# A change to a kernel

A Trainium2 kernel in raw Bass for eight cores. Each change is traced through the code before it is run; then its result is given, and at the end why.

## The inputs

From the reference program:

~~~python
D_MODEL = 1024
BATCH = 16
SEQ = 256
DEPTH = 4
DEC_BATCH = 4
DEC_SEQ = 1024
PAST_LEN = 256
GRID_W = 64
Q_BLOCK = 128
HA = 4
DA = 64
HB = 8
KVB = 2
DB = 64
HC = 8
DC = 64
NA_ROWS = 8
NA_COLS = 16
D_FF = 4 * D_MODEL
N_BRANCH = 3
ROPE_BASE = 10000.0
EPS = 1e-6
NEG = -1e30
QA = 2 * HA * DA
KA = 2 * HA * DA
VA = HA * 2 * DA
QB = HB * DB
KB = KVB * DB
VB = KVB * DB
QC = HC * DC
KC = HC * DC
VC = HC * DC
D_IN = QA + KA + VA + QB + KB + VB + QC + KC + VC + N_BRANCH * D_MODEL
SPLIT_IDX = (QA, QA + KA, QA + KA + VA, QA + KA + VA + QB, QA + KA + VA + QB + KB,
             QA + KA + VA + QB + KB + VB, QA + KA + VA + QB + KB + VB + QC,
             QA + KA + VA + QB + KB + VB + QC + KC, QA + KA + VA + QB + KB + VB + QC + KC + VC)
OUT_A = HA * 2 * DA
OUT_B = HB * DB
OUT_C = HC * DC
def setup_inputs(seed: int = 0) -> dict:
    key = jax.random.key(seed)
    ks = jax.random.split(key, 32)
    f32 = jnp.float32
    def nrm(k, shape, scale):
        return jax.random.normal(k, shape, f32) * scale
    L = PAST_LEN
    return {
        "x_prompt": nrm(ks[0], (BATCH, SEQ, D_MODEL), 1.0),
        "x_sample": nrm(ks[1], (DEC_BATCH, DEC_SEQ, D_MODEL), 1.0),
        "c": nrm(ks[2], (DEC_BATCH, D_MODEL), 1.0),
        "cache_a_k": nrm(ks[3], (DEC_BATCH, DEPTH, L, 2 * HA, DA), 1.0),
        "cache_a_v": nrm(ks[4], (DEC_BATCH, DEPTH, L, HA, 2 * DA), 1.0),
        "cache_b_k": nrm(ks[5], (DEC_BATCH, DEPTH, L, KVB, DB), 1.0),
        "cache_b_v": nrm(ks[6], (DEC_BATCH, DEPTH, L, KVB, DB), 1.0),
        "cache_c_k": nrm(ks[7], (DEC_BATCH, DEPTH, L, HC, DC), 1.0),
        "cache_c_v": nrm(ks[8], (DEC_BATCH, DEPTH, L, HC, DC), 1.0),
        "c_ctx": nrm(ks[9], (D_MODEL,), 1.0),
        "w_mod": nrm(ks[10], (DEPTH, D_MODEL, 6 * D_MODEL), D_MODEL ** -0.5),
        "b_mod": nrm(ks[11], (DEPTH, 6 * D_MODEL), 0.02),
        "g_norm1": 1.0 + nrm(ks[12], (DEPTH, D_MODEL), 0.1),
        "g_norm2": 1.0 + nrm(ks[13], (DEPTH, D_MODEL), 0.1),
        "w_in": nrm(ks[14], (DEPTH, D_MODEL, D_IN), D_MODEL ** -0.5),
        "b_gate": nrm(ks[15], (DEPTH, N_BRANCH * D_MODEL), 0.02),
        "lambda_qk": nrm(ks[16], (DEPTH, 4, DA), 0.1),
        "g_subln": 1.0 + nrm(ks[17], (DEPTH, 2 * DA), 0.1),
        "g_qnorm": 1.0 + nrm(ks[18], (DEPTH, DB), 0.1),
        "g_knorm": 1.0 + nrm(ks[19], (DEPTH, DB), 0.1),
        "rel_bias": nrm(ks[20], (DEPTH, HC, 2 * NA_ROWS - 1, 2 * NA_COLS - 1), 0.1),
        "w_branch_a": nrm(ks[21], (DEPTH, OUT_A, D_MODEL), OUT_A ** -0.5),
        "w_branch_b": nrm(ks[22], (DEPTH, OUT_B, D_MODEL), OUT_B ** -0.5),
        "w_branch_c": nrm(ks[23], (DEPTH, OUT_C, D_MODEL), OUT_C ** -0.5),
        "w_out": nrm(ks[24], (DEPTH, D_MODEL, D_MODEL), D_MODEL ** -0.5),
        "w_ff1": nrm(ks[25], (DEPTH, D_MODEL, D_FF), D_MODEL ** -0.5),
        "w_ff2": nrm(ks[26], (DEPTH, D_FF, D_MODEL), D_FF ** -0.5),
        "g_final": 1.0 + nrm(ks[27], (D_MODEL,), 0.1),
    }
~~~

## The kernel

This version passes the check below. Parts that the changes do not touch are left out, as marked.

~~~python
# ... lines 1 to 3 stand in the diff
import numpy as np
import concourse.bass as bass
import concourse.mybir as mybir
from concourse.bass_utils import run_bass_kernel_spmd
F32 = mybir.dt.float32
BF16 = mybir.dt.bfloat16
AF = mybir.ActivationFunctionType
ALU = mybir.AluOpType
AX = mybir.AxisListType
D = 1024
T = 1024
DEPTH = 4
# ... lines 16 to 24 left out
_SM = {}
_off = 0
for _n, _w in (("cvec", 8), ("bmod", 4 * 48), ("gn1", 32), ("gn2", 32), ("gfin", 8), ("bgate", 4 * 24),
               ("gsub", 4), ("gq", 4), ("gk", 4), ("mb", 20)):
    _SM[_n] = (_off, _w)
    _off += _w
# ... lines 31 to 41 stand in the diff
        self.sem = es.enter_context(nc.semaphore(name))
        self.known = known.get(name, {})
        self.count = 0
        self.table = {}
    def done(self, *key):
        self.count += 1
        self.table[key] = self.count
        return 1
    def at(self, *key):
        return self.known[key] if self.known else 1
# ... lines 52 to 60 left out
PROJ = proj_items()
ROPES = [t for t in PROJ["AB"] if t[1] != "v"]
# ... lines 63 to 125 left out
def attention_steps(mix):
# ... lines 127 to 131 left out
    for g, (j, qp) in enumerate(units):
# ... lines 133 to 136 left out
        for hq in range(2):
            qs = 2 * qp + hq
            for ks in sorted({kt // 2 for kt in C_KT[qs]}) if mix == "C" else own:
                todo.append((((2 * ks + 1, hq * 256, 256, 0), (2 * ks, hq * 256, 256, 256)), ks * 4 + qs))
        for i, (parts, col) in enumerate(todo):
            steps.append(Step(mix, j, qp, parts, col, i == 0, i == len(todo) - 1, g))
# ... lines 143 to 152 stand in the diff
    nc = bass.Bass("TRN2", target_bir_lowering=False)
    es = ExitStack()
    with es:
        def din(name, shape):
            return nc.dram_tensor(name, list(shape), F32, kind="ExternalInput").ap()
# ... lines 158 to 160 left out
        sm_d = din("smalls", [128, NSM])
        lqb_d = din("lqb", [128, 1024])
        cos_d = din("cosT", [128, T])
        sin_d = din("sinT", [128, T])
# ... lines 165 to 171 stand in the diff
        wkvb_d = din("w_kvb", [DEPTH, 128, 2048])
        wgb_d = din("w_gb", [DEPTH, 12, 128, 3072])
        wo_d = din("w_o", [DEPTH, 2, 128, 4096])
        wff1_d = din("w_ff1", [DEPTH, 8, 128, 4096])
# ... lines 176 to 179 left out
        def sb(name, shape, dt):
            return es.enter_context(nc.sbuf_tensor(name, list(shape), dt))
        xT = sb("xT_s", [128, 8, T], F32)
        hT = sb("hT_s", [128, 8, T], BF16)
        arena = sb("arena", [128, 32 * 1024], BF16)
# ... lines 185 to 190 left out
        ones = sb("ones", [128, 128], BF16)
# ... lines 192 to 198 left out
        tf = sb("tf", [128, 8, 512], F32)
# ... lines 200 to 202 left out
        pring = sb("pring", [128, NP, 2, 512], BF16)
        stage = sb("stage", [128, NSTG, 512], F32)
        rcb = sb("rcb", [128, 512], F32)
        Onb = sb("onb", [128, 2, 512], F32)
        dfb = sb("dfb", [128, 2, 512], F32)
        ps = es.enter_context(nc.psum_tensor("psall", [128, 8, 512], F32))
        def tally(name):
            t = Tally(es, nc, name, known)
            tallies.append(t)
            names.append(name)
            return t
# ... lines 214 to 218 left out
        PVD = tally("values_done")
# ... lines 220 to 222 left out
        LND = tally("ln_done")
# ... lines 224 to 229 left out
        RCP = tally("recip_done")
        ACS = tally("act_start")
        EVD = tally("dve_evicted")
        T2D = tally("rot_read")
        FIN = tally("dve_tile_done")
        XND = tally("xnorm_done")
        AND = tally("attn_dve")
        YRD = tally("y_done")
        CKD = tally("c_tile_done")
# ... lines 239 to 244 stand in the diff
        s_sm, s_cos, s_sin, s_lq, s_perm, s_ident = [dsem(n) for n in ("ld_sm", "ld_cos", "ld_sin", "ld_lq", "ld_perm",
                                                                     "ld_ident")]
        s_x = [dsem(f"ld_x{k}") for k in range(8)]
        s_ck = {m: dsem(f"ld_ck{m}") for m in MIXES}
# ... lines 249 to 251 left out
        def QT(mix, j, c0, c1):
            o = (QBOFF if mix == "B" else QOFF) + j * 1024
            return arena[:, o + c0:o + c1]
        def KT(mix, j, c0, c1):
# ... lines 256 to 266 stand in the diff
            return arena[:, c * 1024 + c0: c * 1024 + c1]
        def smc(name, a, b=None):
            o, _ = _SM[name]
            return sm[:, o + a: o + (a + 1 if b is None else b)]
        def bank(name):
            return ps[:, DENSE_NO[name] % 4, :]
# ... lines 273 to 283 left out
        def stage_of(name):
            return stage[:, stage_no[name] % NSTG, :]
# ... lines 286 to 292 left out
        def wait_evicted(pe, prev):
            if prev[0] in "GF" or (prev[0] == "P" and prev[2:4] == ("A", "v") and prev[4] >= 4):
                pe.wait_ge(EVA.sem, EVA.at(*prev))
            else:
                pe.wait_ge(EVD.sem, EVD.at(*prev))
# ... lines 298 to 300 left out
        def pe_mod(pe, l, b, bk=7):
            wait_weights(pe, ("mod", l, b))
            wv = wpart(("mod", l, b), 0, 8, 512)
# ... lines 304 to 309 left out
        def pe_square(pe, l, w, n):
            k, h = norm_order(l, w)[n]
            pe.wait_ge(SQD.sem, SQD.at("N", l, w, n))
            pe.matmul(nbank(h), ones[:, :], sqb[:, n % 4, :], start=k == 0, stop=k == 7).then_inc(
                AUX.sem, AUX.done("sq", l, w, n))
        def pe_rotate(pe, l, t):
            r = ROPES.index(t)
            name = ("P", l) + t
            if t[0] == "B":
# ... lines 319 to 321 left out
                if b >= 2:
                    pe.wait_ge(LND.sem, LND.at("P", l, *bs[b - 2]))
                pe.matmul(ps[:, 6 + b % 2, :], bones[:, :], sqb[:, b % 2, :], start=True, stop=True).then_inc(
                    AUX.sem, AUX.done("bn", *name))
            pe.wait_ge(TMP.sem, TMP.at(*name))
            if r >= 2:
                pe.wait_ge(T2D.sem, T2D.at("P", l, *ROPES[r - 2]))
            pe.matmul(ps[:, 4 + r % 2, :], permb[:, :], tmpb[:, r % 2, :], start=True, stop=True).then_inc(
                AUX.sem, AUX.done("pm", *name))
        def pe_proj(pe, l):
            seen = set()
            for i, t in enumerate(PROJ["AB"]):
                mix, dst, j, h = t
# ... lines 335 to 340 left out
                wv = wpart(b, 0, 8, 256 if b[0] == "kv" else 512)
                if dst == "v" and mix == "A":
                    for k in range(8):
                        pe.wait_ge(HTD.sem, HTD.at(l, 0, k, j // 4))
                        mm = pe.matmul(bank(name), hT[:, k, j * 128:(j + 1) * 128], wv[:, k, :], start=k == 0,
                                       stop=k == 7)
                elif dst == "v":
                    for x in range(4):
                        for k in range(8):
                            mm = pe.matmul(bank(name)[:, x * 128:(x + 1) * 128],
                                           hT[:, k, (4 * j + x) * 128:(4 * j + x + 1) * 128], wv[:, k, 128:256],
                                           start=k == 0, stop=k == 7)
                else:
                    for k in range(8):
                        mm = pe.matmul(bank(name), wv[:, k, j * 128:(j + 1) * 128], hT[:, k, h * 512:(h + 1) * 512],
                                       start=k == 0, stop=k == 7)
                mm.then_inc(MMD.sem, MMD.done(*name))
                if i == 0 and l:
# ... lines 359 to 364 stand in the diff
                b = (dst, l, "C")
# ... lines 366 to 380 stand in the diff
        def pe_scores(pe, l, ip):
            st = STEPS[ip]
            if ip >= 2:
                pe.wait_ge(EXP.sem, EXP.at(l, ip - 2))
# ... lines 385 to 392 left out
            if cbias:
                k1, q0, _, _ = st.parts[0]
                c0, ub = EC_AT[(st.qp, q0 // 256)]
                u0 = c0 + (6 - 2 * k1 + 8 * st.qp - ub) * 64 + q0
# ... lines 397 to 403 stand in the diff
                stop = not cbias or o + n == 512
                for x in range(2):
                    p = slice(64 * x, 64 * x + 64)
                    i = pe.matmul(ps[:, 2 * (ip % 2) + x, o:o + n],
# ... lines 408 to 411 left out
        def wait_values(pe, l, st):
            if st.mix == "A":
                if st.g >= 1:
                    pe.wait_ge(AND.sem, AND.at("c", l, st.g - 1))
# ... lines 416 to 433 stand in the diff
            if st.first:
                wait_values(pe, l, st)
# ... lines 436 to 456 stand in the diff
            pe.wait_ge(SQD.sem, SQD.at("sub", l, g))
            for x in range(2):
                i = pe.matmul(ps[64 * x:64 * x + 64, 7, :], ones[:, 0:64], sqb[:, g // 2 % 2 * 2 + x, :], start=True,
                              stop=True)
# ... lines 461 to 465 left out
        def pe_attention(pe, l):
            for ip in range(N_STEPS + LAG):
                if ip == 0:
                    pe.wait_ge(FIN.sem, FIN.at("P", l, "A", "q", 3, 1))
                    pe.wait_ge(KRD.sem, KRD.at("P", l, "A", "k", 3, 1))
                    pe.wait_ge(s_ck["A"], 16 * (l + 1))
                elif ip == B_FIRST:
                    pe.wait_ge(FIN.sem, FIN.at("P", l, "B", "q", 3, 1))
                    pe.wait_ge(KRD.sem, KRD.at("P", l, "B", "k", 0, 1))
                    pe.wait_ge(s_ck["B"], 16 * (l + 1))
                elif ip == C_FIRST:
                    pe.wait_ge(CKD.sem, CKD.at("P", l, "C", "q", 3, 1))
                    pe.wait_ge(s_ck["C"], 16 * (l + 1))
                if ip < N_STEPS:
                    pe_scores(pe, l, ip)
                if ip == LAG:
# ... lines 482 to 499 stand in the diff
                if c % 2 == 0 and h == 0:
                    wait_weights(pe, b)
                gv = wpart(b, 0, 8, 256)
                bv = wpart(b, 2048, 4, 256)
# ... lines 504 to 510 left out
                if (c, h, br) == (0, 0, 2):
                    pe.wait_ge(AND.sem, AND.at("o", l, "C", 7))
# ... lines 513 to 515 left out
                i.then_inc(MMD.sem, MMD.done("B", l, c, h, br))
        def pe_wo(pe, l):
            for n, (c, h) in enumerate(OORD):
# ... lines 519 to 521 left out
                wv = wpart(b, 0, 8, 512)
# ... lines 523 to 531 left out
        def pe_ffn(pe, l):
            for n, (j, h) in enumerate(FORD):
# ... lines 534 to 536 left out
                wv = wpart(b, 0, 8, 512)
# ... lines 538 to 551 left out
            for n, (c, h) in enumerate(EORD):
                if h == 0:
                    wait_weights(pe, ("e", l, c))
                wv = wpart(("e", l, c), 0, 32, 128)
# ... lines 556 to 594 left out
        def act_rstd(act, l, w, h):
            r = rstd[:, h * 512:(h + 1) * 512]
            act.wait_ge(AUX.sem, AUX.at("sq", l, w, norm_order(l, w).index((7, h))))
            act.activation(out=r, in_=nbank(h), func=AF.Ln, bias=epsc[:, 0:1], scale=1.0 / D).then_inc(
                LND.sem, LND.done("N", l, w, h))
            act.wait_ge(LND.sem, LND.at("N", l, w, h))
# ... lines 601 to 609 left out
        def wait_stage(eng, name):
            i = stage_no[name]
            if i >= NSTG:
                eng.wait_ge(s_st[i % NSTG], 16 * (i // NSTG))
                prev = stage_names[i - NSTG]
                if prev[1] == "C":
                    eng.wait_ge(CKD.sem, CKD.at("P", *prev))
                elif prev[2] == "k":
                    eng.wait_ge(KRD.sem, KRD.at("P", *prev))
        def act_tile(act, l, t):
            mix, dst, j, h = t
            name = ("P", l) + t
            act.wait_ge(MMD.sem, MMD.at(*name))
            if dst == "v":
                wait_stage(act, (l,) + t)
                act.activation(out=stage_of((l,) + t), in_=bank(name), func=AF.Identity).then_inc(
                    STA.sem, STA.done(*name))
                if mix == "A" and j >= 4:
                    act.activation(out=Vt("A", j, 0, 512), in_=bank(name), func=AF.Identity).then_inc(
# ... lines 629 to 631 left out
            if mix == "B":
                bs = [x for x in ROPES if x[0] == "B"]
                b = bs.index(t)
                if b >= 2:
                    act.wait_ge(AUX.sem, AUX.at("bn", "P", l, *bs[b - 2]))
                act.activation(out=sqb[:, b % 2, :], in_=bank(name), func=AF.Square).then_inc(SQD.sem, SQD.done(*name))
            if r >= 2:
                act.wait_ge(AUX.sem, AUX.at("pm", "P", l, *ROPES[r - 2]))
            act.activation(out=tmpb[:, r % 2, :], in_=bank(name), func=AF.Identity,
                           scale=1.0 if mix == "A" else smc("gq" if dst == "q" else "gk", l)).then_inc(
                TMP.sem, TMP.done(*name))
        def act_tile_rstd(act, l, t):
# ... lines 644 to 647 left out
            act.activation(out=tf[:, s + 1, :], in_=ps[:, 6 + b % 2, :], func=AF.Ln, bias=epsc[:, 0:1],
                           scale=1.0 / 64).then_inc(LND.sem, LND.done(*name))
            act.wait_ge(LND.sem, LND.at(*name))
            act.activation(out=tf[:, s + 1, :], in_=tf[:, s + 1, :], func=AF.Exp, scale=-0.5).then_inc(
                RSD.sem, RSD.done(*name))
        def act_tile_keys(act, l, t):
            mix, _, j, h = t
            name = ("P", l) + t
            act.wait_ge(FIN.sem, FIN.at(*name))
            act.activation(out=KT(mix, j, h * 512, (h + 1) * 512), in_=stage_of((l,) + t), func=AF.Identity).then_inc(
# ... lines 658 to 671 left out
        def act_exp(act, l, ip):
            act.wait_ge(SCD.sem, SCD.at(l, ip))
            if ip >= NP:
                act.wait_ge(PVD.sem, PVD.at(l, ip - NP))
            act.activation(out=pring[:, ip % NP, :, :], in_=ps[:, 2 * (ip % 2):2 * (ip % 2) + 2, :], func=AF.Exp,
                           bias=smc("mb", STEPS[ip].col), scale=0.125).then_inc(EXP.sem, EXP.done(l, ip))
# ... lines 678 to 689 stand in the diff
            act.wait_ge(AND.sem, AND.at("d", l, g))
            s = g // 2 % 2 * 2
            act.activation(out=sqb[:, s:s + 2, :], in_=dfb[:, :, :], func=AF.Square).then_inc(
                SQD.sem, SQD.done("sub", l, g))
        def act_subln(act, l, g):
            act.wait_ge(AUX.sem, AUX.at("sub", l, g))
            act.activation(out=ps[:, 7, :], in_=ps[:, 7, :], func=AF.Ln, bias=epsc[:, 0:1],
                           scale=1.0 / 128).then_inc(LND.sem, LND.done("sub", l, g))
            act.wait_ge(LND.sem, LND.at("sub", l, g))
# ... lines 699 to 709 stand in the diff
                    act_subln(act, l, subln_due(ip, 10))
        def act_merge(act, l):
            order = merge_order()
            for n, t in enumerate(order):
                c, _, br = t
                act.wait_ge(MMD.sem, MMD.at("G", l, *t))
                if n >= 4:
                    if order[n - 4][2] == 0:
                        act.wait_ge(EVD.sem, EVD.at("B", l, *order[n - 4]))
# ... lines 719 to 730 left out
        def act_relu(act, l, n):
# ... lines 732 to 734 left out
            act.activation(out=tf[:, 4 + n % 4, :], in_=bank(("F", l) + FORD[n]), func=AF.Relu).then_inc(
# ... lines 736 to 754 left out
        def scalar_program(act):
# ... lines 756 to 758 left out
            for l in range(DEPTH):
                act.wait_ge(DVS.sem, DVS.at("sum", l))
                act.activation(out=tf[:, 2, 130:132], in_=tf[:, 2, 128:130], func=AF.Exp).then_inc(
# ... lines 762 to 776 left out
        def dve_start(dve):
# ... lines 778 to 784 left out
            dve.tensor_scalar(out=identb[:, :], in0=identb[:, :], scalar1=8.0, scalar2=None, op0=ALU.mult).then_inc(
# ... lines 786 to 790 left out
            for l in range(DEPTH):
# ... lines 792 to 794 left out
                dve.tensor_tensor(out=lsm[:, 64:128], in0=lqv[:, b0 + 128:b0 + 192], in1=lqv[:, b0 + 192:b0 + 256],
                                  op=ALU.mult).then_inc(DVS.sem, DVS.done("prod", l))
# ... lines 797 to 805 left out
                dve.tensor_scalar(out=gsl[:, l:l + 1], in0=smc("gsub", l), scalar1=1.0 - lam_init, scalar2=None,
                                  op0=ALU.mult).then_inc(DVS.sem, DVS.done("gsl", l))
            dve.wait_ge(DVS.sem, DVS.at("gsl", DEPTH - 1))
        def dve_mod(dve, l, part):
            par = l % 2
            c0, c1 = (0, 16) if part == 0 else (16, 48)
# ... lines 812 to 816 left out
            dve.scalar_tensor_tensor(out=modA[:, par, part * 8:part * 8 + 8],
                                     in0=mT[:, par, part * 24 + 8:part * 24 + 16], scalar=1.0,
                                     in1=smc(g, l * 8, l * 8 + 8), op0=ALU.add, op1=ALU.mult).then_inc(
                MTD.sem, MTD.done(l, name))
        def dve_mod_block(dve, b):
# ... lines 822 to 825 left out
            if b == 11:
                dve.wait_ge(MTD.sem, MTD.at(0, "block", 11))
                dve.scalar_tensor_tensor(out=modA[:, 0, 8:16], in0=mT[:, 0, 32:40], scalar=1.0, in1=smc("gn2", 0, 8),
                                         op0=ALU.add, op1=ALU.mult).then_inc(MTD.sem, MTD.done(0, "a2"))
        def dve_xnorm(dve, l, w, k, h):
# ... lines 831 to 834 left out
            dve.tensor_tensor(out=tf[:, k % 4, :], in0=xT[:, k, h * 512:(h + 1) * 512],
                              in1=rstd[:, h * 512:(h + 1) * 512], op=ALU.mult).then_inc(XND.sem, XND.done(l, w, k, h))
        def dve_tile(dve, l, t):
            mix, dst, j, h = t
            name = ("P", l) + t
            c0, c1 = h * 512, (h + 1) * 512
            if dst == "v":
# ... lines 842 to 849 stand in the diff
                if mix == "A":
                    i = dve.tensor_tensor(out=o, in0=bank(name), in1=cosT[:, c0:c1], op=ALU.mult)
                else:
                    i = dve.scalar_tensor_tensor(out=o, in0=bank(name), scalar=smc("gq" if dst == "q" else "gk", l),
                                                 in1=cosT[:, c0:c1], op0=ALU.mult, op1=ALU.mult)
                i.then_inc(EVD.sem, EVD.done(*name))
        def dve_tile_out(dve, l, t):
            mix, dst, j, h = t
# ... lines 858 to 861 left out
        def dve_tile_rotated(dve, l, t):
            name = ("P", l) + t
            mix, _, _, h = t
# ... lines 865 to 867 left out
            dve.tensor_tensor(out=b, in0=ps[:, 4 + r % 2, :], in1=sinT[:, h * 512:(h + 1) * 512], op=ALU.mult).then_inc(
                T2D.sem, T2D.done(*name))
            dve.wait_ge(T2D.sem, T2D.at(*name))
            if mix == "A":
                dve.tensor_tensor(out=dve_tile_out(dve, l, t), in0=a, in1=b, op=ALU.add).then_inc(
                    FIN.sem, FIN.done(*name))
            else:
                dve.tensor_tensor(out=a, in0=a, in1=b, op=ALU.add).then_inc(T2D.sem, T2D.done("sum", *name))
        def dve_tile_scaled(dve, l, t):
# ... lines 877 to 880 left out
            dve.tensor_tensor(out=dve_tile_out(dve, l, t), in0=tf[:, s + 2, :], in1=tf[:, s + 1, :],
                              op=ALU.mult).then_inc(FIN.sem, FIN.done(*name))
# ... lines 883 to 896 left out
                        dve_xnorm(dve, l, 0, k, 1)
        def dve_c_tile(dve, l, t):
            _, dst, j, h = t
            name = ("P", l) + t
# ... lines 901 to 930 stand in the diff
                        i = dve.tensor_tensor(out=Onb[p, x, :], in0=Onb[p, x, :], in1=r, op=ALU.mult)
                    else:
                        i = dve.scalar_tensor_tensor(out=dfb[p, x, :], in0=dfb[p, x, :], scalar=neglam[p, l:l + 1],
                                                     in1=r, op0=ALU.mult, op1=ALU.mult)
            i.then_inc(AND.sem, AND.done("o", l, "A", g))
            if g % 2 == 1:
# ... lines 937 to 942 stand in the diff
            for x in range(2):
                for y in range(2):
                    p = slice(64 * y, 64 * y + 64)
                    i = dve.scalar_tensor_tensor(out=OT(2 * hp + x, qp * 512, (qp + 1) * 512)[p, :], in0=dfb[p, x, :],
                                                 scalar=gsl[p, l:l + 1], in1=ps[64 * x:64 * x + 64, 7, :], op0=ALU.mult,
# ... lines 948 to 960 stand in the diff
            for n, t in enumerate(merge_order()):
                c, h, br = t
                acc = tf[:, 4 + c % 2 * 2 + h, :]
                gate = tf[:, n % 4, :]
                dve.wait_ge(EVA.sem, EVA.at("G", l, *t))
                dve.wait_ge(MMD.sem, MMD.at("B", l, *t))
                dve.tensor_tensor(out=acc if br == 0 else gate, in0=bank(("B", l) + t), in1=gate, op=ALU.mult).then_inc(
                    EVD.sem, EVD.done("B", l, *t))
                if br == 0:
                    continue
                dve.wait_ge(EVD.sem, EVD.at("B", l, *t))
# ... lines 972 to 977 left out
        def dve_residual(dve, l, kind, c, h):
# ... lines 979 to 981 left out
            dve.scalar_tensor_tensor(out=xs, in0=bank((kind, l, c, h)), scalar=mT[:, l % 2, col + c:col + c + 1], in1=xs,
                                     op0=ALU.mult, op1=ALU.add).then_inc(EVD.sem, EVD.done(kind, l, c, h))
# ... lines 984 to 990 left out
        def dve_hidden(dve, l, n):
            j, h = FORD[n]
            dve.wait_ge(EVA.sem, EVA.at("F", l, j, h))
            dve.tensor_tensor(out=arena[:, j * 1024 + h * 512:j * 1024 + (h + 1) * 512], in0=tf[:, 4 + n % 4, :],
                              in1=tf[:, 4 + n % 4, :], op=ALU.mult).then_inc(HRD.sem, HRD.done("F", l, j, h))
        def dve_y(dve, k, h):
# ... lines 997 to 999 left out
            dve.scalar_tensor_tensor(out=stage_of(("y", k, h)), in0=xT[:, k, h * 512:(h + 1) * 512],
                                     scalar=smc("gfin", k), in1=rstd[:, h * 512:(h + 1) * 512], op0=ALU.mult,
                                     op1=ALU.mult).then_inc(FIN.sem, FIN.done("y", k, h))
# ... lines 1003 to 1037 left out
        def pool_weights(pool, b):
# ... lines 1039 to 1056 left out
                src = wo_d[l, b[2]]
            elif kind == "f":
                src = wff1_d[l, b[2]]
            else:
                src = wff2_d[l, b[2]]
# ... lines 1062 to 1070 stand in the diff
            dst = arena[:, o:o + nj * 1280].rearrange("p (j n) -> p j n", j=nj)[:, :, 1024:1280]
# ... lines 1072 to 1085 stand in the diff
            pool.dma_start(out=identb[:, :], in_=ident_d[:, :]).then_inc(s_ident, 16)
            for b, _ in WBLK:
                pool_weights(pool, b)
# ... lines 1089 to 1099 stand in the diff
        def sync_program(sp):
            sp.dma_start(out=sm[:, :], in_=sm_d[:, :]).then_inc(s_sm, 16)
            sp.dma_start(out=tf[:, 0:2, :].rearrange("p a b -> p (a b)"), in_=lqb_d[:, :]).then_inc(s_lq, 16)
            for k in range(8):
                sp.dma_start(out=xT[:, k, :], in_=xT_d[k * 128:(k + 1) * 128, :]).then_inc(s_x[k], 16)
            sp.dma_start(out=cosT[:, :], in_=cos_d[:, :]).then_inc(s_cos, 16)
            sp.dma_start(out=sinT[:, :], in_=sin_d[:, :]).then_inc(s_sin, 16)
            for l in range(DEPTH):
                for t in PROJ["AB"] + PROJ["C"]:
                    mix, dst, j, h = t
                    row, _, vn = CTXW[mix]
# ... lines 1111 to 1113 left out
                    if mix == "C":
                        sp.wait_ge(EVD.sem, EVD.at(*name))
                    elif dst == "k":
                        sp.wait_ge(FIN.sem, FIN.at(*name))
# ... lines 1118 to 1120 left out
                    if dst == "k":
                        sp.dma_start(out=nkT_d[l, row + j * 128:row + (j + 1) * 128, h * 512:(h + 1) * 512],
                                     in_=stage_of((l,) + t)).then_inc(s_done, 16)
                    elif mix == "B":
                        sp.dma_start(out=nv_d[l, j * 512:(j + 1) * 512, row:row + vn].rearrange("(t p) c -> p t c", p=128),
                                     in_=stage_of((l,) + t).rearrange("p (t c) -> p t c", t=4)).then_inc(s_done, 16)
                    else:
                        sp.dma_start(out=nv_d[l, j * 128:(j + 1) * 128, row:row + vn],
                                     in_=stage_of((l,) + t)).then_inc(s_done, 16)
            for h in range(2):
                for k in range(8):
                    sp.wait_ge(FIN.sem, FIN.at("y", k, h))
                    sp.dma_start(out=yT_d[k * 128:(k + 1) * 128, h * 512:(h + 1) * 512],
                                 in_=stage_of(("y", k, h))).then_inc(s_st[stage_no[("y", k, h)] % NSTG], 16)
# ... lines 1135 to 1143 left out
def build_program():
    _, counted = build({})
# ... lines 1146 to 1148 left out
GRID_W = 64
ROPE_BASE = 10000.0
def _rope_tables():
    nf = 16
    t = np.arange(T)
    row = (t // GRID_W).astype(np.float32)
# ... lines 1155 to 1172 left out
def _rbx_table(rel_bias):
# ... lines 1174 to 1182 left out
    c0 = np.clip(cq - 8, 0, 48)
# ... lines 1184 to 1193 left out
def _prep(inputs):
    f = lambda a: np.ascontiguousarray(np.asarray(a, dtype=np.float32))
    I = {k: f(v) for k, v in inputs.items()}
# ... lines 1197 to 1230 left out
    w_gb = [np.concatenate([tiles(wi[:, :, C_G + br * 1024:C_G + (br + 1) * 1024], 256), tiles(I[n], 256)], axis=3)
            for br, n in enumerate(("w_branch_a", "w_branch_b", "w_branch_c"))]
    w_gb = np.ascontiguousarray(np.stack(w_gb, axis=2).reshape(DEPTH, 12, 128, 3072))
    shared = dict(lqb=lqb, perm=perm, ident=np.eye(128, dtype=np.float32), w_mod=tiles(I["w_mod"], 512), w_qkv=w_qkv,
# ... lines 1235 to 1241 stand in the diff
        m = dict(shared)
        if c < 4:
            b = c
            m["xT"] = np.ascontiguousarray(I["x_sample"][b].T)
            put(sm, "cvec", I["c"][b].reshape(8, 128).T)
            put(sm, "mb", mb_s)
# ... lines 1248 to 1256 stand in the diff
            m["xT"] = np.ascontiguousarray(I["x_prompt"][4 * j:4 * j + 4].reshape(T, D).T)
            put(sm, "cvec", I["c_ctx"].reshape(8, 128).T)
            put(sm, "mb", mb_p)
            m["ckT"], m["cv"] = zck, zcv
# ... lines 1261 to 1293 left out
~~~

## The check

Each version is built for the chip and then run in the instruction-level simulator with its race detector on. The run must end, and the outputs must be finite and agree with the reference within bounds. A version can fail by a data race, a semaphore race, a deadlock, NaN or inf, wrong values, a read of memory that it has not written, or a refusal by the build. The simulator fills memory that was never written with NaN and refuses most reads of bytes that still belong to an earlier tile.

## Change 1, to the kernel above

~~~diff
--- before.py
+++ after.py
@@ -1,3 +1,4 @@
+import itertools
 import math
 from collections import namedtuple
 from contextlib import ExitStack
@@ -31,11 +32,13 @@
 NSM = _off
 C_KT = {0: [0, 1, 2, 3], 1: [0, 1, 2, 3, 4, 5], 2: [2, 3, 4, 5, 6, 7], 3: [4, 5, 6, 7]}
 QOFF, KOFF, VOFF, OOFF, EOFF = 0, 4096, 9216, 14336, 26624
-QBOFF, KBOFF, VBOFF = OOFF + 8192, EOFF + 3072, EOFF + 4352
+QBOFF, KBOFF, VBOFF = OOFF + 8192, EOFF, EOFF + 1280
+VCOFF = [VOFF + 768 * kt for kt in range(6)] + [EOFF + 3200, EOFF + 3968]
 EC_AT = {(0, 0): (0, 0), (0, 1): (640, 0), (1, 0): (0, 0), (1, 1): (896, 4)}
 NP = 5
 LAG = 3
 CTXW = {"A": (0, 4, 512), "B": (512, 1, 128), "C": (640, 4, 512)}
+CTXV = {"A": (0, 512), "B": (512, 192), "C": (704, 768)}
 MIXES = ("A", "B", "C")
 class Tally:
     def __init__(self, es, nc, name, known):
@@ -143,10 +146,14 @@
     return steps
 STEPS = attention_steps("A") + attention_steps("B") + attention_steps("C")
 B_FIRST, C_FIRST, N_STEPS = 80, 160, len(STEPS)
-FILL_FROM = B_FIRST + 13
+FILL_FROM = B_FIRST + 4
 FILL = {}
-for _n in range(8 * len(PROJ["C"])):
-    FILL.setdefault(FILL_FROM + _n // 3, []).append((PROJ["C"][_n // 8], _n % 8))
+_n = 0
+for _i, _w in enumerate(list(itertools.accumulate(2 if STEPS[_ip - LAG].first else 1 for _ip in range(FILL_FROM, C_FIRST)))):
+    while _n * (C_FIRST - FILL_FROM + 7) < _w * 8 * len(PROJ["C"]):
+        FILL.setdefault(FILL_FROM + _i, []).append((PROJ["C"][_n // 8], _n % 8))
+        _n += 1
+assert _n == 8 * len(PROJ["C"])
 TILE_ENDS = {i: [t for t, k in f if k == 7] for i, f in FILL.items()}
 MOD_AT = {10 * g + 6: 4 + g for g in range(8)}
 def build(known):
@@ -165,7 +172,7 @@
         perm_d = din("perm", [128, 128])
         ident_d = din("ident", [128, 128])
         ckT_d = din("ckT", [DEPTH, 1152, 256])
-        cv_d = din("cv", [DEPTH, 256, 1152])
+        cv_d = din("cv", [DEPTH, 256, 1472])
         rbx_d = din("rbx", [DEPTH, 8, 128, 3072])
         wmod_d = din("w_mod", [DEPTH, 12, 128, 4096])
         wqkv_d = din("w_qkv", [DEPTH, 7, 128, 4096])
@@ -239,6 +246,7 @@
         HRD = tally("hid_done")
         MTD = tally("mod_done")
         DVS = tally("dve_start")
+        ONE = tally("ones_done")
         def dsem(name):
             return es.enter_context(nc.semaphore(name))
         w_a = [dsem(f"weights_a{i}") for i in range(NSLOT)]
@@ -256,11 +264,19 @@
             o = (KBOFF if mix == "B" else KOFF) + j * 1280
             return arena[:, o + c0:o + c1]
         def Vt(mix, kt, c0, c1):
-            o = VBOFF + kt * 128 if mix == "B" else VOFF + kt * 512
+            if mix == "C" and kt >= 8:
+                return dfb[:, :, :].rearrange("p a b -> p (a b)").bitcast(BF16)[:, kt % 8 * 768 + c0:kt % 8 * 768 + c1]
+            o = VOFF + kt * 512 if mix == "A" else VBOFF + kt * 192 if mix == "B" else VCOFF[kt]
             return arena[:, o + c0:o + c1]
-        def ECt(g, x, c0, c1):
-            o = EOFF + g % 2 * 3072 + x * 1536
-            return arena[:, o + c0:o + c1]
+        def Vpairs(mix, kt, n):
+            v = Vt(mix, kt, 0, 1)
+            return bass.AP(v.tensor, v.offset, [list(v.ap[0]), [192, n], [128, 2], [1, 64]])
+        def Vones(mix, kt, n):
+            v = Vt(mix, kt, 64, 65)
+            return bass.AP(v.tensor, v.offset, [list(v.ap[0]), [192, n], [1, 64]])
+        def ECt(g, c0, c1):
+            t = tf[:, g % 2 * 3:g % 2 * 3 + 3, :].rearrange("p a b -> p (a b)").bitcast(BF16)
+            return t[:, c0:c1]
         def OT(c, c0, c1):
             return arena[:, OOFF + c * 1024 + c0: OOFF + c * 1024 + c1]
         def YT(c, c0, c1):
@@ -359,6 +375,8 @@
                     pe_square(pe, l, 0, 15)
                 if i and PROJ["AB"][i - 1][1] != "v":
                     pe_rotate(pe, l, PROJ["AB"][i - 1])
+        def c_bank(t):
+            return ps[:, 6 + PROJ["C"].index(t) % 2, :]
         def pe_fill(pe, l, ip):
             for t, k in FILL.get(ip, []):
                 _, dst, j, h = t
@@ -366,15 +384,17 @@
                 if k == 0:
                     wait_weights(pe, b)
                     i = PROJ["C"].index(t)
-                    if i:
-                        pe.wait_ge(EVD.sem, EVD.at("P", l, *PROJ["C"][i - 1]))
+                    if i >= 2:
+                        pe.wait_ge(EVD.sem, EVD.at("P", l, *PROJ["C"][i - 2]))
+                    elif i:
+                        pe.wait_ge(AND.sem, AND.at("s", l, "A", 7))
                     else:
-                        pe.wait_ge(AND.sem, AND.at("s", l, "A", 7))
+                        pe.wait_ge(AND.sem, AND.at("o", l, "A", 6))
                 wv = wpart(b, 0, 8, 512)
                 if dst == "v":
-                    mm = pe.matmul(ps[:, 7, :], hT[:, k, j * 128:(j + 1) * 128], wv[:, k, :], start=k == 0, stop=k == 7)
+                    mm = pe.matmul(c_bank(t), hT[:, k, j * 128:(j + 1) * 128], wv[:, k, :], start=k == 0, stop=k == 7)
                 else:
-                    mm = pe.matmul(ps[:, 7, :], wv[:, k, j * 128:(j + 1) * 128], hT[:, k, h * 512:(h + 1) * 512],
+                    mm = pe.matmul(c_bank(t), wv[:, k, j * 128:(j + 1) * 128], hT[:, k, h * 512:(h + 1) * 512],
                                    start=k == 0, stop=k == 7)
                 if k == 7:
                     mm.then_inc(MMD.sem, MMD.done("P", l, *t))
@@ -397,7 +417,7 @@
                 if (ip - C_FIRST) % 7 == 2:
                     pe.wait_ge(s_ec[st.g % 2], 16 * (4 * l + st.g // 2 + 1))
                 for x in range(2):
-                    t = ECt(st.g, x, u0, u0 + 128)
+                    t = ECt(st.g, x * 1536 + u0, x * 1536 + u0 + 128)
                     b = bass.AP(t.tensor, t.offset, [list(t.ap[0]), [128, 2], [1, 256]])
                     pe.matmul(ps[:, 2 * (ip % 2) + x, :], identb[:, :], b, start=True, stop=False)
             for kt, q0, n, o in st.parts:
@@ -416,18 +436,19 @@
                 if st.g >= 2:
                     pe.wait_ge(AND.sem, AND.at("s" if st.g % 2 else "o", l, "A", st.g - 2))
             elif st.mix == "B":
-                if st.g == 0:
-                    pe.wait_ge(AND.sem, AND.at("c", l, 7))
-                else:
-                    pe.wait_ge(LND.sem, LND.at("den", l, "B", st.g - 1))
-                if st.g >= 2:
-                    pe.wait_ge(AND.sem, AND.at("o", l, "B", st.g - 2))
+                pe.wait_ge(AND.sem, AND.at("x", l, st.g - 1) if st.g else AND.at("c", l, 7))
+            elif st.g >= 2:
+                pe.wait_ge(AND.sem, AND.at("o", l, "C", st.g - 2))
+            elif st.g == 1:
+                for t in PROJ["C"][-2:]:
+                    pe.wait_ge(EVD.sem, EVD.at("P", l, *t))
             else:
-                pe.wait_ge(AND.sem, AND.at("o", l, "C", st.g - 2) if st.g >= 2 else AND.at("o", l, "B", 6 + st.g))
-                if st.g == 0:
-                    pe.wait_ge(LND.sem, LND.at("den", l, "B", 7))
-        def dbank(st):
-            return 6 if st.mix == "B" else 6 + st.g % 2
+                pe.wait_ge(AND.sem, AND.at("x", l, 7))
+        def vbank(st, x):
+            return 4 + x + (2 * (st.g % 2) if st.mix == "C" else 0)
+        def v_and_ones(st, kt, x):
+            c = 64 * x + (192 * st.j if st.mix == "C" else 0)
+            return Vt(st.mix, kt, c, c + 128)
         def pe_values(pe, l, ip):
             st = STEPS[ip]
             pe.wait_ge(EXP.sem, EXP.at(l, ip))
@@ -436,21 +457,19 @@
             for kt, q0, n, o in st.parts:
                 stop = st.last and o + n == 512
                 for x in range(2):
-                    p = pring[:, ip % NP, x, o:o + n]
-                    if st.mix == "A":
-                        h = 2 * (st.j % 2) + x
-                        i = pe.matmul(ps[:, 4 + x, q0:q0 + n], Vt("A", kt, h * 128, h * 128 + 128), p, start=st.first,
-                                      stop=stop)
-                    else:
-                        c = 64 * (x if st.mix == "B" else 2 * st.j + x)
-                        pe.matmul(ps[64 * x:64 * x + 64, 4 + st.g % 2, q0:q0 + n], Vt(st.mix, kt, c, c + 64), p,
-                                  start=st.first, stop=stop)
-            if st.mix == "A" and st.last:
+                    h = 2 * (st.j % 2) + x
+                    i = pe.matmul(ps[:, vbank(st, x), q0:q0 + n],
+                                  Vt("A", kt, h * 128, h * 128 + 128) if st.mix == "A" else v_and_ones(st, kt, x),
+                                  pring[:, ip % NP, x, o:o + n], start=st.first, stop=stop)
+            if st.mix != "A":
+                i.then_inc(PVD.sem, PVD.done(l, ip))
+                return
+            if st.last:
                 i.then_inc(VLD.sem, VLD.done(l, st.g))
             for kt, q0, n, o in st.parts:
                 stop = st.last and o + n == 512
                 for x in range(2):
-                    i = pe.matmul(ps[64 * x:64 * x + 64, dbank(st), q0:q0 + n], ones[:, 0:64],
+                    i = pe.matmul(ps[64 * x:64 * x + 64, 6 + st.g % 2, q0:q0 + n], ones[:, 0:64],
                                   pring[:, ip % NP, x, o:o + n], start=st.first, stop=stop)
             i.then_inc(PVD.sem, PVD.done(l, ip))
         def pe_subln(pe, l, g):
@@ -482,18 +501,20 @@
                     pe.wait_ge(EVA.sem, EVA.at("P", l, "A", "v", 7, 0))
                     pe.wait_ge(EVD.sem, EVD.at("P", l, "A", "v", 3, 0))
                 elif ip == B_FIRST + LAG:
+                    pe.wait_ge(ONE.sem, ONE.at(l, "B"))
                     pe.wait_ge(EVD.sem, EVD.at("P", l, "B", "v", 1, 0))
                 elif ip == C_FIRST + LAG:
+                    pe.wait_ge(ONE.sem, ONE.at(l, "C"))
                     pe.wait_ge(CKD.sem, CKD.at("P", l, "C", "v", 7, 0))
                 for m, first in (("A", 0), ("B", B_FIRST), ("C", C_FIRST)):
                     if ip == first + LAG:
                         for i in range(2):
                             pe.wait_ge(s_cv[m][i], 16 * (l + 1))
+                pe_fill(pe, l, ip)
                 if ip >= LAG:
                     pe_values(pe, l, ip - LAG)
                 if subln_due(ip, 9) is not None:
                     pe_subln(pe, l, subln_due(ip, 9))
-                pe_fill(pe, l, ip)
         def pe_merge(pe, l):
             for c, h, br in merge_order():
                 b = ("g", l, c // 2, br)
@@ -678,12 +699,12 @@
         def act_epilogue(act, l, ip):
             st = STEPS[ip]
             g = st.g
-            den = ps[:, dbank(st), :]
-            out = den if st.mix == "A" else rcb[:, :]
-            act.wait_ge(PVD.sem, PVD.at(l, ip))
-            if st.mix == "B" and g or st.mix == "C":
-                act.wait_ge(AND.sem, AND.at("o", l, st.mix, g - 1) if g else AND.at("o", l, "B", 7))
-            act.activation(out=out, in_=den, func=AF.Ln).then_inc(LND.sem, LND.done("den", l, st.mix, g))
+            out = ps[:, 6 + g % 2, :] if st.mix == "A" else rcb[:, :]
+            if st.mix == "A":
+                act.wait_ge(PVD.sem, PVD.at(l, ip))
+            else:
+                act.wait_ge(AND.sem, AND.at("r", l, st.mix, g))
+            act.activation(out=out, in_=out, func=AF.Ln).then_inc(LND.sem, LND.done("den", l, st.mix, g))
             act.wait_ge(LND.sem, LND.at("den", l, st.mix, g))
             act.activation(out=out, in_=out, func=AF.Exp, scale=-1.0).then_inc(RCP.sem, RCP.done(l, st.mix, g))
         def act_square(act, l, g):
@@ -699,11 +720,12 @@
             act.activation(out=ps[:, 7, :], in_=ps[:, 7, :], func=AF.Exp, scale=-0.5).then_inc(
                 RSD.sem, RSD.done("sub", l, g))
         def act_attention(act, l):
-            for ip in range(N_STEPS + 3):
+            for ip in range(N_STEPS + 4):
                 if ip < N_STEPS:
                     act_exp(act, l, ip)
-                if ip >= 3 and STEPS[ip - 3].last:
-                    act_epilogue(act, l, ip - 3)
+                for late, mixes in ((3, "A"), (4, "BC")):
+                    if 0 <= ip - late < N_STEPS and STEPS[ip - late].last and STEPS[ip - late].mix in mixes:
+                        act_epilogue(act, l, ip - late)
                 if subln_due(ip, 7) is not None:
                     act_square(act, l, subln_due(ip, 7))
                 if subln_due(ip, 10) is not None:
@@ -842,8 +864,11 @@
                 if mix == "A" and j >= 4:
                     return
                 dve.wait_ge(STA.sem, STA.at(*name))
-                o = Vt("A", j, 0, 512) if mix == "A" else arena[:, VBOFF + j * 512:VBOFF + (j + 1) * 512]
-                dve.tensor_copy(out=o, in_=bank(name)).then_inc(EVD.sem, EVD.done(*name))
+                if mix == "A":
+                    i = dve.tensor_copy(out=Vt("A", j, 0, 512), in_=bank(name))
+                else:
+                    i = dve.tensor_copy(out=Vpairs("B", 4 * j, 4), in_=bank(name).rearrange("p (t x c) -> p t x c", t=4, x=2))
+                i.then_inc(EVD.sem, EVD.done(*name))
             else:
                 o = tf[:, rope_row(t) + 2, :]
                 dve.wait_ge(TMP.sem, TMP.at(*name))
@@ -901,30 +926,29 @@
             c0, c1 = h * 512, (h + 1) * 512
             dve.wait_ge(MMD.sem, MMD.at(*name))
             if dst == "q":
-                dve.tensor_copy(out=QT("C", j, c0, c1), in_=ps[:, 7, :]).then_inc(EVD.sem, EVD.done(*name))
+                dve.tensor_copy(out=QT("C", j, c0, c1), in_=c_bank(t)).then_inc(EVD.sem, EVD.done(*name))
                 dve.wait_ge(EVD.sem, EVD.at(*name))
                 dve.engine_nop().then_inc(CKD.sem, CKD.done(*name))
                 return
             wait_stage(dve, (l,) + t)
-            dve.tensor_copy(out=stage_of((l,) + t), in_=ps[:, 7, :]).then_inc(EVD.sem, EVD.done(*name))
+            dve.tensor_copy(out=stage_of((l,) + t), in_=c_bank(t)).then_inc(EVD.sem, EVD.done(*name))
             dve.wait_ge(EVD.sem, EVD.at(*name))
-            o = KT("C", j, c0, c1) if dst == "k" else Vt("C", j, 0, 512)
-            dve.tensor_copy(out=o, in_=stage_of((l,) + t)).then_inc(CKD.sem, CKD.done(*name))
+            if dst == "k":
+                i = dve.tensor_copy(out=KT("C", j, c0, c1), in_=stage_of((l,) + t))
+            else:
+                i = dve.tensor_copy(out=Vpairs("C", j, 4),
+                                    in_=stage_of((l,) + t).rearrange("p (t x c) -> p t x c", t=4, x=2))
+            i.then_inc(CKD.sem, CKD.done(*name))
         def dve_epilogue(dve, l, ip):
             st = STEPS[ip]
-            g, c0, c1 = st.g, st.qp * 512, (st.qp + 1) * 512
-            if st.mix != "A":
-                dve.wait_ge(RCP.sem, RCP.at(l, st.mix, g))
-                dve.tensor_tensor(out=OT((4 if st.mix == "B" else 8) + st.j, c0, c1), in0=ps[:, 4 + g % 2, :],
-                                  in1=rcb[:, :], op=ALU.mult).then_inc(AND.sem, AND.done("o", l, st.mix, g))
-                return
+            g = st.g
             dst = dfb if g % 2 else Onb
             dve.wait_ge(VLD.sem, VLD.at(l, g))
             dve.tensor_copy(out=dst[:, :, :], in_=ps[:, 4:6, :]).then_inc(AND.sem, AND.done("c", l, g))
             dve.wait_ge(AND.sem, AND.at("c", l, g))
             dve.wait_ge(RCP.sem, RCP.at(l, "A", g))
             for x in range(2):
-                r = ps[64 * x:64 * x + 64, dbank(st), :]
+                r = ps[64 * x:64 * x + 64, 6 + g % 2, :]
                 for y in range(2):
                     p = slice(64 * y, 64 * y + 64)
                     if g % 2 == 0:
@@ -937,6 +961,35 @@
                 dve.wait_ge(AND.sem, AND.at("o", l, "A", g))
                 dve.tensor_tensor(out=dfb[:, :, :], in0=dfb[:, :, :], in1=Onb[:, :, :], op=ALU.add).then_inc(
                     AND.sem, AND.done("d", l, g))
+        def dve_sums(dve, l, ip):
+            st = STEPS[ip]
+            g = st.g
+            dve.wait_ge(PVD.sem, PVD.at(l, ip))
+            if g or st.mix == "C":
+                dve.wait_ge(AND.sem, AND.at("o", l, st.mix, g - 1) if g else AND.at("o", l, "B", 7))
+            else:
+                dve.wait_ge(AND.sem, AND.at("d", l, 7))
+            for x in range(2):
+                i = dve.tensor_copy(out=rcb[64 * x:64 * x + 64, :], in_=ps[64 - 64 * x:128 - 64 * x, vbank(st, x), :])
+            i.then_inc(AND.sem, AND.done("r", l, st.mix, g))
+            if st.mix == "B":
+                for x in range(2):
+                    p = slice(64 * x, 64 * x + 64)
+                    i = dve.tensor_copy(out=Onb[p, g % 2, :], in_=ps[p, vbank(st, x), :])
+                i.then_inc(AND.sem, AND.done("x", l, g))
+        def dve_scaled(dve, l, ip):
+            st = STEPS[ip]
+            g, c0, c1 = st.g, st.qp * 512, (st.qp + 1) * 512
+            dve.wait_ge(RCP.sem, RCP.at(l, st.mix, g))
+            if st.mix == "B":
+                dve.wait_ge(AND.sem, AND.at("x", l, g))
+                i = dve.tensor_tensor(out=OT(4 + st.j, c0, c1), in0=Onb[:, g % 2, :], in1=rcb[:, :], op=ALU.mult)
+            else:
+                for x in range(2):
+                    p = slice(64 * x, 64 * x + 64)
+                    i = dve.tensor_tensor(out=OT(8 + st.j, c0, c1)[p, :], in0=ps[p, vbank(st, x), :], in1=rcb[p, :],
+                                          op=ALU.mult)
+            i.then_inc(AND.sem, AND.done("o", l, st.mix, g))
         def dve_subln(dve, l, g):
             dve.wait_ge(RSD.sem, RSD.at("sub", l, g))
             hp, qp = g // 4, g // 2 % 2
@@ -948,13 +1001,18 @@
                                                  op1=ALU.mult)
             i.then_inc(AND.sem, AND.done("s", l, "A", g))
         def dve_attention(dve, l):
-            for ip in range(N_STEPS + 3):
+            for ip in range(N_STEPS + 5):
                 if l == 0 and ip in MOD_AT:
                     dve_mod_block(dve, MOD_AT[ip])
+                if 0 <= ip - 3 < N_STEPS and STEPS[ip - 3].last:
+                    if STEPS[ip - 3].mix == "A":
+                        dve_epilogue(dve, l, ip - 3)
+                    else:
+                        dve_sums(dve, l, ip - 3)
                 for t in TILE_ENDS.get(ip, []):
                     dve_c_tile(dve, l, t)
-                if ip >= 3 and STEPS[ip - 3].last:
-                    dve_epilogue(dve, l, ip - 3)
+                if ip >= 5 and STEPS[ip - 5].last and STEPS[ip - 5].mix != "A":
+                    dve_scaled(dve, l, ip - 5)
                 if subln_due(ip, 10) is not None:
                     dve_subln(dve, l, subln_due(ip, 10))
         def dve_merge(dve, l):
@@ -1062,9 +1120,11 @@
             n = {"kv": 2048, "g": 3072}.get(kind, 4096)
             pool.dma_start(out=wring[:, sl, 0:n], in_=src).then_inc(w_a[sl], 16)
         def pool_context(pool, l, mix):
-            row, nj, vn = CTXW[mix]
+            row, nj, _ = CTXW[mix]
+            vrow, vn = CTXV[mix]
             if mix == "C":
                 pool.wait_ge(PVD.sem, PVD.at(l, B_FIRST - 1))
+                pool.wait_ge(AND.sem, AND.at("s", l, "A", 7))
             elif l:
                 pool.wait_ge(MMD.sem, MMD.at("E", l - 1, *EORD[-1]))
             o = KBOFF if mix == "B" else KOFF
@@ -1072,14 +1132,20 @@
             pool.dma_start(out=dst, in_=ckT_d[l, row:row + nj * 128, :].rearrange("(j p) k -> p j k", p=128)).then_inc(
                 s_ck[mix], 16)
             for t in range(2):
-                pool.dma_start(out=Vt(mix, 8 + t, 0, vn), in_=cv_d[l, t * 128:(t + 1) * 128, row:row + vn]).then_inc(
+                pool.dma_start(out=Vt(mix, 8 + t, 0, vn), in_=cv_d[l, t * 128:(t + 1) * 128, vrow:vrow + vn]).then_inc(
                     s_cv[mix][t], 16)
+            if mix == "B":
+                pool.memset(Vones("B", 0, 8), 1.0).then_inc(ONE.sem, ONE.done(l, "B"))
+            elif mix == "C":
+                pool.memset(Vones("C", 0, 24), 1.0)
+                pool.memset(Vones("C", 6, 8), 1.0).then_inc(ONE.sem, ONE.done(l, "C"))
         def pool_bias(pool, l, g):
-            if g == 1:
-                pool.wait_ge(PVD.sem, PVD.at(l, C_FIRST - 1))
-            elif g:
+            if g == 0:
+                pool.wait_ge(FIN.sem, FIN.at("P", l, *ROPES[-1]))
+                pool.wait_ge(FIN.sem, FIN.at("P", l, *ROPES[-2]))
+            elif g > 1:
                 pool.wait_ge(SCD.sem, SCD.at(l, C_FIRST + 7 * (g - 1) - 1))
-            pool.dma_start(out=arena[:, EOFF + g % 2 * 3072:EOFF + g % 2 * 3072 + 3072], in_=rbx_d[l, g]).then_inc(
+            pool.dma_start(out=ECt(g, 0, 3072), in_=rbx_d[l, g]).then_inc(
                 s_ec[g % 2], 16)
         def gpsimd_program(pool):
             pool.dma_start(out=permb[:, :], in_=perm_d[:, :]).then_inc(s_perm, 16)
@@ -1089,11 +1155,11 @@
                 if b[0] == "q" and b[2] == "A":
                     pool_context(pool, b[1], "A")
                     pool_context(pool, b[1], "B")
+                elif b[0] == "kv":
                     pool_bias(pool, b[1], 0)
+                    pool_bias(pool, b[1], 1)
                 elif b[0] == "v" and b[2] == "C":
                     pool_context(pool, b[1], "C")
-                elif b[0] == "g" and b[2:] == (0, 0):
-                    pool_bias(pool, b[1], 1)
                 elif b[0] == "g" and b[2:] == (1, 0):
                     for g in range(2, 8):
                         pool_bias(pool, b[1], g)
@@ -1235,7 +1301,12 @@
                   w_kvb=np.ascontiguousarray(w_kvb), w_gb=w_gb, w_o=tiles(I["w_out"], 512),
                   w_ff1=tiles(I["w_ff1"], 512), w_ff2=tiles(I["w_ff2"], 128))
     zck = np.zeros((DEPTH, 1152, 256), np.float32)
-    zcv = np.zeros((DEPTH, 256, 1152), np.float32)
+    def context_values(a, b, c_):
+        def pairs(v):
+            v = v.reshape(DEPTH, 256, -1, 2, 64)
+            return np.concatenate([v[:, :, :, 0], np.ones_like(v[:, :, :, 0]), v[:, :, :, 1]], axis=3).reshape(DEPTH, 256, -1)
+        return np.ascontiguousarray(np.concatenate([a.reshape(DEPTH, 256, 512), pairs(b), pairs(c_)], axis=2))
+    zcv = context_values(*(np.zeros((DEPTH, 256, n), np.float32) for n in (512, 128, 512)))
     maps = []
     for c in range(NCORE):
         sm = base.copy()
@@ -1248,9 +1319,7 @@
             ck = np.concatenate([I["cache_a_k"][b].reshape(DEPTH, 256, 512), I["cache_b_k"][b].reshape(DEPTH, 256, 128),
                                  I["cache_c_k"][b].reshape(DEPTH, 256, 512)], axis=2)
             m["ckT"] = np.ascontiguousarray(ck.transpose(0, 2, 1))
-            m["cv"] = np.ascontiguousarray(np.concatenate(
-                [I["cache_a_v"][b].reshape(DEPTH, 256, 512), I["cache_b_v"][b].reshape(DEPTH, 256, 128),
-                 I["cache_c_v"][b].reshape(DEPTH, 256, 512)], axis=2))
+            m["cv"] = context_values(I["cache_a_v"][b], I["cache_b_v"][b], I["cache_c_v"][b])
             m["cosT"], m["sinT"], m["rbx"] = cos_s, sin_s, rbx_s
         else:
             j = c - 4
~~~

### Trace

1. Hunks in order:
 - Imports and offsets: `KBOFF`, `VBOFF` move to `EOFF`; `VCOFF`, `CTXV` are new.
 - `FILL_FROM` goes from `B_FIRST + 13` to `B_FIRST + 4`, and `FILL` is weighted by `.first`.
 - `cv` is 1472 wide; the `ONE` tally is new.
 - `Vt`, `Vpairs`, `Vones`: arena V in 192-column pairs, C context V in `dfb`.
 - `ECt`: bias moves into `tf` rows 0-5.
 - `pe_fill`: banks 6/7 alternate, with new waits on `AND`/`EVD`.
 - `pe_scores`, `wait_values`, `vbank`, `pe_values`: sums come from ones columns.
 - `pe_attention`: `ONE` waits; `pe_fill` moves before `pe_values` and `pe_subln`.
 - `act_epilogue`, `act_attention`: B and C one trip later.
 - DVE: pair copies, `dve_sums`, `dve_scaled`, new loop order.
 - Pool: memsets, `pool_bias` waits and position.
 - Host: `context_values`.

2. Arena ranges. B keys are 26624..27904. B values are 10 × 192 = 1920 columns, 27904..29824. C values kt 0-5 are 9216..13824, below `OOFF` 14336. Kt 6 and 7 start at 29824 and 30592 and end at 31360, below 32768. `dfb` holds 1024 fp32, or 2048 bf16, and kt 8, 9 need 1536. Nothing overlaps within one phase.

3. Ones columns. `Vones("C", 0, 24)` covers 24 × 192 = 4608 columns, which is kt 0-5; `Vones("C", 6, 8)` covers 1536, which is kt 6-7. Kt 8-9 take their ones from `np.ones_like`. PE waits on `ONE.at(l, "C")`, so every column has a writer before its first read. The first C memset has no increment, but each Q7 core runs its own instructions in order, and the second completes only when all cores are done. With `c = 64 * x`, x=0 gives [v0, ones] and x=1 gives [ones, v1], and `dve_sums` reads partitions `64 - 64 * x`. These match.

4. `dfb` reuse. Does the context DMA land while A still uses it? `pool.wait_ge(AND.sem, AND.at("s", l, "A", 7))` precedes it, and that is the last subln read. Closed for memory; the wait depends on A's subln finishing.

5. `tf` as bias. `pool_bias(0)` waits on FIN of `ROPES[-1]` and `ROPES[-2]`; FIN is the last read of the rope rows. The gates rewrite `tf` only after `MMD.at("G", ...)`, and G matmuls follow the scores on PE, where matmuls complete in program order. The WBLK order is left out, so whether a weight needed before the last rope follows the "kv" block cannot be decided.

6. The fill schedule by hand. `PROJ["C"]` has 8 q, 8 k and 8 v tiles, so 192 matmuls. B groups are ten steps long, so `.first` holds at 90, 100, ..., 150 for `_ip - 3` in 81..156: seven times. The total weight is 76 + 7 = 83, equal to `C_FIRST - FILL_FROM + 7`, so the assert holds. Items are added while `_n * 83 < w * 192`:
 - ip 84, w=1: n = 0, 1, 2.
 - ip 85, w=2: n up to 4.
 - ip 86, w=3: n up to 6.
 - ip 87, w=4: n = 7, 8, 9.
 Middle and last trips stay in range; the last key is 159.
 So tile 0 ends at ip 87, and tile 1, k=0 (n=8) is also issued at ip 87.

7. Waits of those tiles. Tile 0 waits on `AND.at("o", l, "A", 6)`, the last DVE read of bank 6 for group 6, produced without later PE work. Tile 1 waits on `AND.at("s", l, "A", 7)`, because bank 7 carries group 7's denominators and subln sums. Does that increment arrive without PE passing this wait?

8. The chain behind `"s", l, "A", 7`. `dve_subln` waits on `RSD.at("sub", l, 7)`. `act_subln` produces it and waits on `AUX.at("sub", l, 7)`. `pe_subln` produces that on PE, at the trip where `subln_due(ip, 9)` is 7. `act_subln` runs at `subln_due(ip, 10)`, one trip later, after `act_exp(act, l, ip)` of that trip, which waits on `SCD.at(l, ip)` from PE's scores.

9. Where is group 7 due? The body of `subln_due` is left out, but printed lines bound it. Call the trips base+7, base+9 and base+10. `act_square` waits on `AND.at("d", l, g)`, which needs `"o"` of group 7, which needs `RCP.at(l, "A", 7)`. ACT makes that in `act_epilogue` at ip - 3 = 79, ip 82, before the square in the same trip. The passing code therefore needs base + 7 ≥ 82, so base ≥ 75. The old wait in tile 0, first issued at ip 93 after that trip's `pe_subln`, also bounds it above. A count from the group's last step gives base 79; one from the next group's first step gives 80.

10. Run against ip 87. With base 79, `pe_subln` for group 7 stands at ip 88 and `act_subln` at ip 89; with base 80, at 89 and 90. PE at ip 87 issues `pe_scores`, then `pe_fill`, and halts on `"s", l, "A", 7`. It never reaches `pe_subln` at 88. ACT reaches `act_square` at 86, then stops at `act_exp` of 88 for scores PE has not issued. DVE stops for RSD, and Pool's C context waits on `"s", l, "A", 7`, the same increment as PE. The cycle is closed on every schedule. Only base 75, 76 or 77 would escape, since `act_subln` also needs scores of base+10 ≤ 87, and none of those matches a step or group boundary. In the old code the first fill trip was 93, behind both placements, which is why the same wait passed.

11. Moving `pe_fill` ahead of `pe_subln` does not decide it with base 79: ip 87 precedes 88 either way.

12. Remaining places. B values at group g wait on `"x"` of g - 1, after both banks are copied to SBUF; banks 4/5 are then free. C groups 0 and 1 use banks 4/5 and 6/7; g=1 waits on EVD of the last two fill tiles, covering both banks. `rcb` is rewritten only after the previous `"o"`. `Vpairs` copies have matching 4 × 2 × 64 shapes. `bass.AP(t.tensor, t.offset, ...)` on the bitcast `tf` depends on unseen bitcast behaviour.

13. Forecast: in layer 0 the tensor queue is expected to wait at ip 87 for the normalisation of A's group 7, whose own matmul stands later on that queue. The arithmetic of the fill is certain; the due trip is bounded by printed waits and natural placements all fall too late. The bitcast and WBLK order rank below as mere possibilities. A deadlock is expected first.

Verdict before the run: it deadlocks (chance of passing: 9 in 100).

### Result

The version deadlocked.

~~~text
DeadlockException: Deadlock detected!
simulate(): machine quiescent with 5 timeline(s) still parked — deadlock:
  Core 0: ACT waits for PE, PE waits for DVE, DVE waits for ACT.
  Core 0: ACT is stuck at I-23050 (EventSemaphore, just before kernel.py:697): scores_done (Sem103) is 88 and must be >= 89. PE I-2815 (Matmult, kernel.py:427) would add 1, but comes 10 instructions after I-2805, where PE is stuck; 775 more instructions would add to it.
  Core 0: PE is stuck at I-2805 (EventSemaphore, just before kernel.py:397): attn_dve (Sem121) is 23 and must be >= 24. DVE I-28746 (TensorScalarPtr, kernel.py:999) would add 1, but comes 4 instructions after I-28742, where DVE is stuck; 232 more instructions would add to it.
  Core 0: DVE is stuck at I-28742 (EventSemaphore, just before kernel.py:999): rstd_done (Sem107) is 15 and must be >= 16. ACT I-23059 (Activation, kernel.py:720) would add 1, but comes 9 instructions after I-23050, where ACT is stuck; 58 more instructions would add to it.
  Core 0: PL is stuck at I-428 (EventSemaphore, just before kernel.py:1132): attn_dve (Sem121) is 23 and must be >= 24. DVE I-28746 (TensorScalarPtr, kernel.py:999) would add 1, but comes 4 instructions after I-28742, where DVE is stuck; 232 more instructions would add to it.
  Core 0: SP is stuck at I-97 (EventSemaphore, just before kernel.py:1188): dve_evicted (Sem117) is 33 and must be >= 34. DVE I-28749 (TensorCopy, kernel.py:934) would add 1, but comes 7 instructions after I-28742, where DVE is stuck; 510 more instructions would add to it.
~~~

## Trying a fix

Steps 7 to 10 found this: PE waits for `attn_dve` 24, `"s"` of A's group 7; ACT waits for `scores_done` 89, trip 88; DVE waits for `rstd_done` 16. Tile 1 must start once that trip's scores suffice for `act_subln`, so `FILL_FROM` moves; its bank-7 wait stays.

~~~diff
--- before.py
+++ after.py
@@ -147,5 +147,5 @@
 STEPS = attention_steps("A") + attention_steps("B") + attention_steps("C")
 B_FIRST, C_FIRST, N_STEPS = 80, 160, len(STEPS)
-FILL_FROM = B_FIRST + 4
+FILL_FROM = B_FIRST + 7
 FILL = {}
 _n = 0
~~~

The weights from 87 to 159 sum to 73 + 7 = 80, the new divisor, so the assert holds. Item 8 needs 640 < 192w, so tile 1 starts at trip 90, after that trip's scores. `pe_subln` of group 7, likely at 88, then precedes its wait. Later tiles are packed slightly tighter but still end by 159. The untested B and C epilogues and bitcast operands may hide a second fault. Chance of passing: 77 in 100.

The patched version passed the check.

The run confirms that starting the fill at trip 87, with tile 1 at trip 90, ends the deadlock; the patched version was not run on a chip. It cures the fault: group 7's `pe_subln` now stands ahead of the wait, and no wait is added. The fill starts three trips later than in change 1, and still six trips before the old trip 93. The trip 88 for `pe_subln` was a guess at the left-out `subln_due`, marked as likely.

## Why change 1 failed

A wait whose producer needs later work of the same queue never ends. The rule comes from the in-order queues in the code and from the message. The earlier kernel carried this wait too, on its first tile, but at ip 93, behind group 7's `pe_subln` and the scores that ACT needed.

A chip would hang as well (not run): the Trainium skill's page on hangs names unsatisfiable semaphore waits as a cause.

The trace in hindsight. The forecast was right, and by the true cause. Steps 7, 8 and 10 decided it, and they hold: step 10 has PE "halts on `"s", l, "A", 7`" at ip 87 while ACT "stops at `act_exp` of 88".

Steps 9 and 10 rested on the left-out body of `subln_due`; "none of those matches a step or group boundary" was a guess. In the message, the instruction that would add to `rstd_done` comes nine after ACT's halt. That fits base 79 if each exp is three instructions and `act_subln` is four, counts which the message does not print.

Steps 5 and 12 left the WBLK order and the bitcast bias view open. The deadlock does not settle them; the patched version changes only `FILL_FROM` and passes, so neither fails this check.

To carry over. When work is moved earlier on an in-order engine queue, follow each wait of the moved work back through the other engines, and check that no producer needs an instruction that now stands later on the same queue.
